# Two transformer blocks: stick-breaking attention, MLP, chunked attention, pooling, gated feed-forward

A Trainium2 kernel in Tile, and a series of changes to it. Each change is traced through the code, then its result is given.

The kernel passes 256 tokens through two blocks as one list of `units`, each a slab of weights with an `mm` and an `evac` function. At step i the loop loads the raw weights of unit i + 3 on the sync queue, splits those of unit i + 2 into high and low float32r parts on the scalar and vector engines, and runs the matmuls of unit i. Side work such as norms, attention and operand preparation is attached to the places A, B, C and E of a step by `at`, and delayed by counts of `clock` through `later`. Data lives in a ring of 50 SBUF slots and smaller tagged pools, and PSUM is two pools of four one-bank tiles. The framework derives slot releases and semaphore waits from the order in which the code traces writes and reads.

## The inputs

The reference program's inputs, by name, type and shape:

~~~text
x: float32 [1, 256, 2048]
positions: int32 [1, 256]
norm_mix: float32 [1, 2048]
norm_mlp: float32 [1, 2048]
final_norm: float32 [2048]
sb_w_qkv: float32 [1, 2048, 6144]
sb_w_o: float32 [1, 2048, 2048]
hg_w_in: float32 [0, 2048, 8192]
hg_lb_logits: float32 [1, 2048]
hg_g_norm: float32 [0, 128]
hg_w_o: float32 [0, 2048, 2048]
mla_w_dkv: float32 [0, 2048, 1344]
mla_q_norm: float32 [0, 768]
mla_kv_norm: float32 [0, 512]
mla_w_uq: float32 [0, 768, 3072]
mla_w_ukv: float32 [0, 512, 4096]
mla_w_o: float32 [0, 2048, 2048]
mlp_w1: float32 [1, 2048, 8192]
mlp_w2: float32 [1, 8192, 2048]
pre_mix_g_2: float32 [1, 2048]
w_in_2: float32 [1, 2048, 4096]
rel_bias_2: float32 [1, 8, 257]
pool_w_2: float32 [1, 4, 256, 256]
pool_scale_2: float32 [1, 1024]
w_o_2: float32 [1, 2048, 2048]
post_mix_g_2: float32 [1, 2048]
pre_ffn_g_2: float32 [1, 2048]
w_up_2: float32 [1, 2048, 11264]
conv_w_2: float32 [1, 3, 11264]
conv_b_2: float32 [1, 11264]
w_down_2: float32 [1, 5632, 2048]
post_ffn_g_2: float32 [1, 2048]
~~~

## The kernel

This version passes the check below.

~~~python
from contextlib import ExitStack
import concourse.bass as bass
import concourse.tile as tile
from concourse import mybir
from concourse._compat import with_exitstack
from concourse.masks import make_identity
F32 = mybir.dt.float32
F32R = mybir.dt.float32r
AF = mybir.ActivationFunctionType
ALU = mybir.AluOpType
AX = mybir.AxisListType
P = 128
T = 256
D = 2048
KD = D // P
NC = D // 512
HEADS1 = 16
HEADS2 = 8
NQ = 4
F2 = 5632
FC = 4
FT = F2 // P // FC
FTILES = 2 * FC * FT
EPS = 1e-6
RING = 50
GROUP = 8
BLK = 128
CHUNK = 64
HALVES = (slice(0, 256), slice(256, 512))
class Unit:
    def __init__(self, src, blocks, width, mm, evac):
        self.src = src
        self.blocks = blocks
        self.width = width
        self.mm = mm
        self.evac = evac
        self.acc = None
        self.halves = []
    def w(self, j):
        for a, b, hi, lo in self.halves:
            if a <= j < b:
                s = slice((j - a) * self.width, (j - a + 1) * self.width)
                return hi[:, s], lo[:, s]
        raise IndexError(j)
@with_exitstack
def tile_two_blocks(ctx: ExitStack, tc: tile.TileContext, xT, x_tok, w_q_k, w_v, w_o, w1, w2,
                    w_q_k2, w_u2, w_v2, w_pool, w_o2, w_up, w_down,
                    g_mix, vecs, g_fin, g_post, g_post2, rel, out):
    nc = tc.nc
    V, A, G, PE = nc.vector, nc.scalar, nc.gpsimd, nc.tensor
    const = ctx.enter_context(tc.tile_pool(name="const", bufs=1))
    wp = ctx.enter_context(tc.tile_pool(name="wp", bufs=3))
    ring = ctx.enter_context(tc.tile_pool(name="ring", bufs=RING))
    tmp = ctx.enter_context(tc.tile_pool(name="tmp", bufs=1))
    psa = ctx.enter_context(tc.tile_pool(name="psa", bufs=4, space=bass.MemoryType.PSUM))
    psx = ctx.enter_context(tc.tile_pool(name="psx", bufs=4, space=bass.MemoryType.PSUM))
    def slot(dt, name):
        return ring.tile([P, 512], dt, tag="slot", name=name)
    def t256(name):
        return tmp.tile([P, T], F32, tag="t256", name=name, bufs=10)
    def t384(name):
        return tmp.tile([P, 384], F32, tag="t384", name=name, bufs=6)
    def small(name):
        return tmp.tile([P, 8], F32, tag="small", name=name, bufs=10)
    def rbt(name):
        return tmp.tile([P, T], F32, tag="rb", name=name, bufs=2)
    def aux(name):
        return psx.tile([P, 512], F32, tag="aux", name=name)
    def accum(name):
        return psa.tile([P, 512], F32, tag="acc", name=name)
    units = []
    tasks = {}
    queue = {}
    late = {}
    hurried = set()
    clock = [0]
    st = {}
    def at(step, place, fn):
        tasks.setdefault((step, place), []).append(fn)
    def run(step, place):
        for fn in tasks.pop((step, place), []):
            fn()
    def later(n, fn):
        if st.get("now"):
            fn()
        else:
            queue.setdefault(clock[0] + n, []).append(fn)
    def hold(first, n, step=None, place="A"):
        for k in range(first, first + n):
            late[k] = (first + n if step is None else step, place)
    def hi_copy(dst, src, scale=1.0):
        A.activation(out=dst[:, 0:T], in_=src, func=AF.Copy, scale=scale)
    def lo_copy(dst, src):
        V.tensor_tensor(out=dst[:, T:2 * T], in0=src, in1=dst[:, 0:T].bitcast(F32), op=ALU.subtract)
    def lo_scaled(dst, src, g):
        V.scalar_tensor_tensor(out=dst[:, T:2 * T], in0=src, scalar=g,
                               in1=dst[:, 0:T].bitcast(F32), op0=ALU.mult, op1=ALU.subtract)
    def load(i):
        u = units[i]
        n = u.blocks * u.width
        u.raw = wp.tile([P, 2048], F32, tag="raw", name=f"raw{i}", bufs=3)
        nc.sync.dma_start(out=u.raw[:, 0:n], in_=u.src)
    def halves(i):
        u = units[i]
        b0 = (u.blocks + 1) // 2
        for a, b in ((0, b0), (b0, u.blocks)):
            hi = wp.tile([P, 1024], F32R, tag="hi", name=f"hi{i}_", bufs=6)
            lo = wp.tile([P, 1024], F32R, tag="lo", name=f"lo{i}_", bufs=6)
            u.halves.append((a, b, hi, lo))
            yield a * u.width, b * u.width, hi, lo
    def split(i, eng=V):
        raw = units[i].raw
        for a, b, hi, lo in halves(i):
            hi, lo = hi[:, 0:b - a], lo[:, 0:b - a]
            A.activation(out=hi, in_=raw[:, a:b], func=AF.Copy)
            yield lambda a=a, b=b, hi=hi, lo=lo: eng.tensor_tensor(
                out=lo, in0=raw[:, a:b], in1=hi.bitcast(F32), op=ALU.subtract)
    def block(u, j, op, first, last):
        hi, lo = u.w(j)
        if last:
            PE.matmul(u.acc[:, 0:T], lhsT=lo, rhs=op[:, 0:T], start=False, stop=False)
            PE.matmul(u.acc, lhsT=hi, rhs=op, start=False, stop=True)
        else:
            PE.matmul(u.acc, lhsT=hi, rhs=op, start=first, stop=False)
            PE.matmul(u.acc[:, 0:T], lhsT=lo, rhs=op[:, 0:T], start=False, stop=False)
    def features(u, ops, order=None, part=None):
        order = range(u.blocks) if order is None else order
        a, b = part or (0, len(order))
        n = len(order)
        if a == 0:
            u.acc = accum("acc")
        def lead(k):
            PE.matmul(u.acc, lhsT=u.w(order[k])[0], rhs=ops[order[k]], start=k == 0, stop=k == n - 1)
        def rest(k):
            PE.matmul(u.acc[:, 0:T], lhsT=u.w(order[k])[1], rhs=ops[order[k]][:, 0:T], start=False, stop=False)
        for g in range(a, b, GROUP):
            some = range(g, min(g + GROUP, b))
            for f in ((rest, lead) if b == n and some[-1] == n - 1 and g else (lead, rest)):
                for k in some:
                    f(k)
    def pair(i, ops, order, tail, mid=None, end=None):
        u, v = units[i], units[i + 1]
        n = len(order)
        features(u, ops, order, (0, n - tail))
        if mid:
            mid()
        features(v, ops, order, (0, n - tail))
        features(u, ops, order, (n - tail, n))
        features(v, ops, order, (n - tail, n))
        if end:
            end()
    def keep_warm(n):
        ps = aux("ps_warm")
        for _ in range(n):
            PE.matmul(ps[:, 0:P], lhsT=ones, rhs=ones, start=True, stop=True)
    def nothing(u):
        pass
    def tokens(some, accs, first, last, one_by_one):
        wide = [slice(0, 512)]
        todo = [(n, k, t, c) for n, (u, _) in enumerate(some) for k in range(u.blocks)
                for t in range(2) for c in (HALVES if len(accs) > 2 and t else wide)]
        if one_by_one:
            todo.sort(key=lambda x: (x[2], x[3].start))
        for n, k, t, c in todo:
            u, ops = some[n]
            hi, lo = u.w(k)
            xh = ops[k][:, t * P:(t + 1) * P]
            xl = ops[k][:, T + t * P:T + (t + 1) * P]
            acc = accs[2][:, c] if c.start else accs[t][:, c]
            PE.matmul(acc, lhsT=xh, rhs=hi[:, c], start=first and n == k == 0, stop=False)
            PE.matmul(acc, lhsT=xh, rhs=lo[:, c], start=False, stop=False)
            PE.matmul(acc, lhsT=xl, rhs=hi[:, c], start=False,
                      stop=last and n == len(some) - 1 and k == u.blocks - 1)
    def token_units(srcs, ops, evac, apart=0):
        accs = []
        at_k = 0
        i0, n = len(units), len(srcs)
        def mine(j, at_k):
            u = units[i0 + j]
            return u, [ops[at_k + k] for k in range(u.blocks)]
        for j, (src, nk) in enumerate(srcs):
            def mm(u, j=j, at_k=at_k):
                if j == 0:
                    accs.extend(accum("acc") for _ in range(3 if apart else 2))
                if j < n - apart:
                    tokens([mine(j, at_k)], accs, j == 0, j == n - 1, False)
                elif j == n - apart:
                    ks = [at_k + sum(x[1] for x in srcs[j:m]) for m in range(j, n)]
                    tokens([mine(j + m, k) for m, k in enumerate(ks)], accs, j == 0, True, True)
            def ev(u, j=j):
                if j == n - 1:
                    evac(accs)
            units.append(Unit(src, nk, 512, mm, ev))
            at_k += nk
    def whole(u):
        t = t256("half")
        A.activation(out=t, in_=u.acc[:, T:2 * T], func=AF.Copy)
        return t
    def squares(src, col):
        junk = slot(F32, "junk")[:, 0:src.shape[-1]]
        A.activation(out=junk, in_=src, func=AF.Square, accum_out=col)
    def root(src, dst):
        n = src.shape[-1]
        v = small("var")
        V.tensor_scalar(out=v[:, 0:n], in0=src, scalar1=1.0 / D, scalar2=EPS, op0=ALU.mult, op1=ALU.add)
        G.tensor_tensor(out=dst, in0=v[:, 0:n], in1=mhalf[:, 0:n], op=ALU.pow)
    def diag(col):
        dg = t256("diag")
        for t in range(2):
            V.tensor_scalar(out=dg[:, t * P:(t + 1) * P], in0=ident, scalar1=col[:, t:t + 1],
                            scalar2=None, op0=ALU.mult)
        return dg
    def spread(name):
        st[name] = rbt(name)
        ps = aux("ps_rb")
        PE.matmul(ps[:, 0:T], lhsT=ones, rhs=st[name + "_d"], start=True, stop=True)
        A.activation(out=st[name], in_=ps[:, 0:T], func=AF.Copy)
    def column_root(cols, dst):
        v = small("v")
        V.tensor_reduce(out=v[:, 0:1], in_=cols, axis=AX.X, op=ALU.add)
        root(v[:, 0:1], dst)
    def factor_of(c, rb, col):
        for t in range(2):
            column_root(c[:, 4 * t:4 * t + 4], c[:, 8 + t:9 + t])
        st[col] = c[:, 8:10]
        st[rb + "_d"] = diag(st[col])
    def columns(name):
        st[name] = const.tile([P, 16], F32, name=name)
        return st[name]
    resT = {}
    turned = {}
    def turn(n):
        for b in range(2):
            ps = aux("ps_turn")
            for t in range(2):
                for c in range(2):
                    f = 2 * b + c
                    PE.transpose(ps[:, c * T + t * P:c * T + (t + 1) * P],
                                 resT[n, t][:, f * P:(f + 1) * P], ident)
            turned[n, b] = ps
    def operands(ops, n, gain, order=(0, 1, 2, 3)):
        for f in order:
            m = 4 * n + f
            ops[m] = slot(F32R, "a")
            src, g = turned[n, f // 2][:, (f % 2) * T:(f % 2 + 1) * T], gains[gain][:, m:m + 1]
            hi_copy(ops[m], src, g)
            lo_scaled(ops[m], src, g)
    xin = []
    res = []
    def res_of(m):
        return res[m // 2][:, (m % 2) * T:(m % 2 + 1) * T]
    qk = {}
    zz = {}
    A1 = {}
    o1 = {}
    V1 = {}
    def evac_scaled(store, h, part, r):
        def f(u):
            if part == 0:
                store[h] = slot(F32, "qk")
            t = whole(u)
            def by_factor():
                V.tensor_tensor(out=store[h][:, part * T:(part + 1) * T], in0=t, in1=st[r], op=ALU.mult)
            def g():
                V.tensor_tensor(out=t, in0=u.acc[:, 0:T], in1=t, op=ALU.add)
                if r in st:
                    by_factor()
                else:
                    unscaled.append(by_factor)
            later(1, g)
        return f
    unscaled = []
    def scale_some(n):
        for fn in unscaled[0:n]:
            fn()
        del unscaled[0:n]
    def mm_start(u):
        for v in units[0:3]:
            v.acc = accum("acc") if v is not units[2] else aux("acc")
        for n in range(5):
            if n < 4:
                for v in units[0:3]:
                    for k in range(4 * n, 4 * n + 4):
                        PE.matmul(v.acc, lhsT=v.w(k)[0], rhs=xin[k], start=k == 0, stop=False)
            if n > 0:
                for v in units[0:3]:
                    for k in range(4 * n - 4, 4 * n):
                        PE.matmul(v.acc[:, 0:T], lhsT=v.w(k)[1], rhs=xin[k][:, 0:T], start=False, stop=k == KD - 1)
    def mm_spread(rb, ops):
        def f(u):
            features(u, ops, None, (0, KD // 2))
            spread(rb)
            features(u, ops, None, (KD // 2, KD))
        return f
    SPREAD1 = 7
    for h in range(HEADS1):
        for part in range(2):
            i = len(units)
            mm = (mm_start if i == 0 else nothing if i < 3 else
                  mm_spread("rb1", xin) if i == SPREAD1 else (lambda u: features(u, xin)))
            units.append(Unit(w_q_k[h, part], KD, BLK, mm, evac_scaled(qk, h, part, "rb1")))
    hold(0, 1, 2, "A")
    hold(1, 1, 2, "B")
    for t in range(2):
        at(2 + t, "B", lambda t=t: load_tokens(t))
        for n in range(NC):
            at(5 + t, ("ABCC", "BBCC")[t][n], lambda n=n, t=t: squares(resT[n, t], st["c1"][:, 4 * t + n:4 * t + n + 1]))
    at(4, "B", lambda: load_vectors())
    at(9, "C", lambda: prepare())
    at(SPREAD1, "A", lambda: factor_of(st["c1"], "rb1", "col1"))
    for k in range(4):
        at(SPREAD1 + 1 + k // 3, "ABC"[k % 3], lambda: scale_some(2))
    def sb_scores(h):
        ps = aux("ps_z")
        q, k = qk[h][:, 0:T], qk[h][:, T:2 * T]
        PE.matmul(ps[:, 0:T], lhsT=k[:, 0:P], rhs=q, start=True, stop=True)
        PE.matmul(ps[:, T:T + P], lhsT=k[:, P:T], rhs=q[:, P:T], start=True, stop=True)
        zz[h] = ps
    def later_only(ap, fill):
        d = ap[:, 0:384].rearrange("p (b q) -> p b q", b=3)[:, 0:3:2, :]
        G.affine_select(out=d, in_=d, pattern=[[0, 2], [1, P]], compare_op=ALU.is_gt,
                        fill=fill, base=0, channel_multiplier=-1)
    scale = float(P) ** -0.5
    def sb_chain(h):
        z, e = t384("z"), t384("e")
        V.tensor_scalar(out=z, in0=zz[h][:, 0:384], scalar1=scale, scalar2=None, op0=ALU.mult)
        V.scalar_tensor_tensor(out=e, in0=z, scalar=-1.0, in1=z, op0=ALU.mult, op1=ALU.min)
        zz[h] = (z, e)
        def a():
            A.activation(out=e, in_=e, func=AF.Exp)
            A.activation(out=e, in_=e, func=AF.Ln, bias=1.0)
            later(1, b)
        def b():
            V.scalar_tensor_tensor(out=e, in0=z, scalar=0.0, in1=e, op0=ALU.max, op1=ALU.add)
            later_only(e, 0.0)
            later(1, c)
        def c():
            hi, lo = slot(F32R, "sp_hi"), slot(F32R, "sp_lo")
            A.activation(out=hi[:, 0:384], in_=e, func=AF.Copy)
            zz[h] = (z, e, hi, lo)
            later(1, d)
        def d():
            _, _, hi, lo = zz[h]
            V.tensor_tensor(out=lo[:, 0:384], in0=e, in1=hi[:, 0:384].bitcast(F32), op=ALU.subtract)
        later(1, a)
    def sb_sums(h):
        z, sp, hi, lo = zz[h]
        ps = aux("ps_s")
        PE.matmul(ps[:, 0:384], lhsT=tri, rhs=hi[:, 0:384], start=True, stop=False)
        PE.matmul(ps[:, 0:384], lhsT=tri, rhs=lo[:, 0:384], start=False, stop=False)
        PE.matmul(ps[:, P:T], lhsT=ones, rhs=sp[:, T:384], start=False, stop=True)
        zz[h] = (z, ps)
    def sb_chain_c(h):
        z, ps = zz.pop(h)
        a = slot(F32, "A1")
        V.tensor_tensor(out=z, in0=z, in1=ps[:, 0:384], op=ALU.subtract)
        later_only(z, -1e30)
        A1[h] = a
        later(1, lambda: A.activation(out=a[:, 0:384], in_=z, func=AF.Exp))
    for h in range(HEADS1):
        s = max(2 * h, SPREAD1 - 1 + 3 * h // 2)
        at(s + 2, "E", lambda h=h: sb_scores(h))
        at(s + 3, "A", lambda h=h: sb_chain(h))
        at(s + 4, "E", lambda h=h: sb_sums(h))
        at(s + 5, "A", lambda h=h: sb_chain_c(h))
    def evac_values(vt, c, col):
        def f(accs):
            vt[c] = []
            for t in range(2):
                v = slot(F32, "V")
                A.activation(out=v, in_=accs[t], func=AF.Copy, scale=st[col][:, t:t + 1])
                vt[c].append(v)
        return f
    def attend(h, probs, vt, o):
        c, d = h // 4, (h % 4) * P
        ps = aux("ps_o")
        PE.matmul(ps[:, 0:T], lhsT=vt[c][0][:, d:d + P], rhs=probs[h][:, 0:T], start=True, stop=False)
        PE.matmul(ps[:, P:T], lhsT=vt[c][1][:, d:d + P], rhs=probs[h][:, T:384], start=False, stop=True)
        o[h] = ps
    def attend_out(h, o):
        t, ps = slot(F32R, "o"), o[h]
        hi_copy(t, ps[:, 0:T])
        later(1, lambda: lo_copy(t, ps[:, 0:T]))
        o[h] = t
    BV1 = len(units)
    for c in range(4):
        token_units([(w_v[c, j], 4) for j in range(4)], xin, evac_values(V1, c, "col1"))
    for c in range(3):
        for j in range(4):
            s = BV1 + 4 * c + 4 + j
            at(s, "E", lambda h=4 * c + j: attend(h, A1, V1, o1))
            at(s + 1, "A", lambda h=4 * c + j: attend_out(h, o1))
    a2 = {}
    a4 = {}
    def evac_residual(n, then=None):
        def f(accs):
            for t in range(2):
                V.tensor_tensor(out=resT[n, t], in0=accs[t], in1=resT[n, t], op=ALU.add)
            if then:
                later(1, lambda: then(n))
        return f
    def squares2(n):
        for t in range(2):
            squares(resT[n, t], st["c2"][:, 4 * t + n:4 * t + n + 1])
    BO1 = len(units)
    at(BO1, "A", lambda: columns("c2"))
    for j in range(4):
        at(BO1 + j // 2, "E", lambda h=12 + j: attend(h, A1, V1, o1))
        at(BO1 + j // 2 + 1, "A", lambda h=12 + j: attend_out(h, o1))
    for n in range(NC):
        token_units([(w_o[n, j], 4) for j in range(4)], o1, evac_residual(n, squares2))
        if n < NC - 1:
            at(len(units), "E", lambda n=n: turn(n))
            at(len(units) + 1, "A", lambda n=n: operands(a2, n, "mlp"))
    def last_turn(ops, gain, then):
        def f():
            turn(NC - 1)
            operands(ops, NC - 1, gain)
            then()
        return f
    hid = {}
    def evac_hidden(f):
        def g(u):
            t, w = whole(u), t256("sq_relu")
            def h():
                V.tensor_tensor(out=t, in0=u.acc[:, 0:T], in1=t, op=ALU.add)
                V.scalar_tensor_tensor(out=t, in0=t, scalar=0.0, in1=st["rb2"], op0=ALU.max, op1=ALU.mult)
                later(1, square)
            def square():
                A.activation(out=w, in_=t, func=AF.Square)
                hid[f] = slot(F32R, "hid")
                hi_copy(hid[f], w)
                later(1, lambda: lo_copy(hid[f], w))
            later(1, h)
        return g
    def pairs(first, ops, n, tail, mid=None, end=None):
        def f(m):
            if m == 0:
                return lambda u: pair(first, ops, list(range(n)), tail, mid, end)
            if m == 1:
                return nothing
            return lambda u: features(u, ops)
        hold(first, 2)
        hurried.add(first - 1)
        return f
    def last_sums(n):
        for t in range(2):
            r, w, i = resT[n, t], slot(F32, "w"), 4 * t + n
            st["normed", n, t] = w
            squares(r, st["c3"][:, i:i + 1])
            V.tensor_tensor(out=w, in0=r, in1=bc[n], op=ALU.mult)
            squares(w, st["c4"][:, i:i + 1])
    bc = []
    def broadcast(src):
        bc.clear()
        for n in range(NC):
            t = slot(F32, "gain")
            nc.gpsimd.dma_start(out=t, in_=src[:, n * 512:(n + 1) * 512])
            bc.append(t)
    for q in range(NQ):
        last = q == NQ - 1
        if q == 0:
            mm = pairs(len(units), a2, KD, 4, last_turn(a2, "mlp", lambda: factor_of(st["c2"], "rb2", "col2")),
                       lambda: spread("rb2"))
        else:
            mm = lambda f: (lambda u: features(u, a2))
        for f in range(KD):
            units.append(Unit(w1[q, f], KD, BLK, mm(f), evac_hidden(f)))
        if last:
            at(len(units), "A", lambda: (broadcast(g_fin), columns("c3"), columns("c4")))
        for n in range(NC):
            token_units([(w2[q, n, j], 4) for j in range(4)], hid, evac_residual(n, last_sums if last else None))
            if last and n < NC - 1:
                at(len(units), "E", lambda n=n: turn(n))
                at(len(units) + 1, "A", lambda n=n: operands(a4, n, "both"))
    B2 = len(units)
    def factor34():
        c, s, w = small("col34"), small("s4"), small("w4")
        for t in range(2):
            column_root(st["c3"][:, 4 * t:4 * t + 4], c[:, t:t + 1])
            V.tensor_reduce(out=s[:, t:t + 1], in_=st["c4"][:, 4 * t:4 * t + 4], axis=AX.X, op=ALU.add)
        st["col3"], st["col34"] = c, c[:, 4:6]
        V.tensor_tensor(out=c[:, 2:4], in0=c[:, 0:2], in1=c[:, 0:2], op=ALU.mult)
        V.tensor_tensor(out=w[:, 0:2], in0=s[:, 0:2], in1=c[:, 2:4], op=ALU.mult)
        root(w[:, 0:2], w[:, 2:4])
        V.tensor_tensor(out=c[:, 4:6], in0=c[:, 0:2], in1=w[:, 2:4], op=ALU.mult)
        st["rb34_d"] = diag(c[:, 4:6])
    def normed(n):
        for t in range(2):
            resT[n, t] = st.pop(("normed", n, t))
            A.activation(out=resT[n, t], in_=resT[n, t], func=AF.Copy, scale=st["col3"][:, t:t + 1])
    for n in range(NC):
        at(B2 + 4 + 2 * n, "B", lambda n=n: normed(n))
    qk2 = {}
    ss = {}
    P2 = {}
    o2 = {}
    V2 = {}
    mm = pairs(len(units), a4, KD, 4, last_turn(a4, "both", factor34), lambda: spread("rb34"))
    for h in range(HEADS2):
        for part in range(2):
            units.append(Unit(w_q_k2[h, part], KD, BLK, mm(2 * h + part), evac_scaled(qk2, h, part, "rb34")))
    def ca_scores(h):
        ps = aux("ps_s2")
        q, k = qk2[h][:, 0:T], qk2[h][:, T:2 * T]
        PE.matmul(ps[:, 0:P], lhsT=q[:, 0:P], rhs=k[:, 0:P], start=True, stop=True)
        PE.matmul(ps[:, P:384], lhsT=q[:, P:T], rhs=k, start=True, stop=True)
        b = tmp.tile([P, 384], F32, tag="bias", name="bias", bufs=2)
        nc.sync.dma_start(out=b, in_=rel[h])
        G.memset(b[0:CHUNK, CHUNK:P], -1e30)
        G.memset(b[0:CHUNK, P + 3 * CHUNK:384], -1e30)
        ss[h] = (ps, b)
    tiles = ((0, P), (P, 384))
    def ca_chain(h):
        ps, b = ss[h]
        s, c = t384("s"), small("mx")
        ss[h] = s
        V.scalar_tensor_tensor(out=s, in0=ps[:, 0:384], scalar=scale, in1=b, op0=ALU.mult, op1=ALU.add)
        for n, (x0, x1) in enumerate(tiles):
            V.tensor_reduce(out=c[:, n:n + 1], in_=s[:, x0:x1], axis=AX.X, op=ALU.max, negate=True)
        def e():
            for n, (x0, x1) in enumerate(tiles):
                A.activation(out=s[:, x0:x1], in_=s[:, x0:x1], func=AF.Exp, bias=c[:, n:n + 1],
                             accum_out=c[:, 2 + n:3 + n])
            later(1, f)
        def f():
            V.reciprocal(out=c[:, 4:6], in_=c[:, 2:4])
            for n, (x0, x1) in enumerate(tiles):
                V.tensor_scalar(out=s[:, x0:x1], in0=s[:, x0:x1], scalar1=c[:, 4 + n:5 + n],
                                scalar2=None, op0=ALU.mult)
        later(1, e)
    def ca_turn(h):
        s = ss[h]
        ps = aux("ps_pt")
        for n in range(3):
            PE.transpose(ps[:, n * P:(n + 1) * P], s[:, n * P:(n + 1) * P], ident)
        ss[h] = ps
    def ca_keep(h):
        p = slot(F32, "P2")
        A.activation(out=p[:, 0:384], in_=ss.pop(h)[:, 0:384], func=AF.Copy)
        P2[h] = p
    for h in range(HEADS2):
        s = B2 + max(2 * h, 1)
        at(s + 2, "E", lambda h=h: ca_scores(h))
        at(s + 3, "A", lambda h=h: ca_chain(h))
        at(s + 4, "E", lambda h=h: ca_turn(h))
        at(s + 5, "A", lambda h=h: ca_keep(h))
    BU = len(units)
    pooled = {}
    def counts():
        st["inv"] = []
        for n in range(2):
            iv = slot(F32, "inv")
            for k in range(2):
                w = 2 << (2 * n + k)
                V.memset(iv[:, k * T:(k + 1) * T], 1.0 / w)
                V.tensor_scalar(out=pos[:, 16:32], in0=pos[:, 0:16], scalar1=float(w), scalar2=None, op0=ALU.min)
                V.reciprocal(out=iv[:, k * T:k * T + 16], in_=pos[:, 16:32])
            st["inv"].append(iv)
    at(BU, "C", counts)
    def padded(name):
        return tmp.tile([P, 16 + T], F32, tag="pad", name=name, bufs=3)
    def evac_u(m):
        def f(u):
            g = m // 2
            t, x = whole(u), padded("u")
            G.memset(x[:, 0:16], 0.0)
            def sums():
                V.tensor_tensor(out=t, in0=u.acc[:, 0:T], in1=t, op=ALU.add)
                V.tensor_tensor(out=x[:, 16:16 + T], in0=t, in1=st["rb34"], op=ALU.mult)
                y = padded("y")
                G.tensor_tensor(out=y[:, 2:272], in0=x[:, 2:272], in1=x[:, 1:271], op=ALU.add)
                for k in range(1, g + 1):
                    w, sh = padded("w"), 1 << k
                    G.tensor_tensor(out=w[:, 2 * sh:272], in0=y[:, 2 * sh:272], in1=y[:, sh:272 - sh], op=ALU.add)
                    y = w
                mean = t256("mean")
                G.tensor_tensor(out=mean, in0=y[:, 16:272],
                                in1=st["inv"][g // 2][:, (g % 2) * T:(g % 2 + 1) * T], op=ALU.mult)
                G.tensor_tensor(out=mean, in0=mean, in1=x[:, 16:272], op=ALU.subtract)
                pooled[m] = slot(F32R, "pooled")
                def keep():
                    hi_copy(pooled[m], mean)
                    later(1, lambda: lo_copy(pooled[m], mean))
                later(3, keep)
            later(1, sums)
        return f
    for m in range(8):
        units.append(Unit(w_u2[m], KD, BLK, lambda u: features(u, a4), evac_u(m)))
    BV2 = len(units)
    token_units([(w_v2[0, j], 4) for j in range(4)], a4, evac_values(V2, 0, "col34"))
    def mm_pool(u):
        for g in range(4):
            ps = aux("ps_pool")
            for dt in range(2):
                half = ps[:, dt * T:(dt + 1) * T]
                for kt in range(2):
                    hi, lo = u.w(g * 4 + kt * 2 + dt)
                    op = pooled[2 * g + kt]
                    PE.matmul(half, lhsT=hi, rhs=op[:, 0:T], start=kt == 0, stop=False)
                    PE.matmul(half, lhsT=hi, rhs=op[:, T:2 * T], start=False, stop=False)
                    PE.matmul(half, lhsT=lo, rhs=op[:, 0:T], start=False, stop=kt == 1)
            for dt in range(2):
                m = 2 * g + dt
                half, by = ps[:, dt * T:(dt + 1) * T], gains["pool"][:, m:m + 1]
                o2[8 + m] = slot(F32R, "p")
                hi_copy(o2[8 + m], half, by)
                lo_scaled(o2[8 + m], half, by)
    units.append(Unit(w_pool, 16, BLK, mm_pool, nothing))
    token_units([(w_v2[1, j], 4) for j in range(4)], a4, evac_values(V2, 1, "col34"))
    BO2 = len(units)
    for h in range(8):
        s = BV2 + 4 + h if h < 4 else BO2
        at(s, "E", lambda h=h: attend(h, P2, V2, o2))
        at(s + 1, "A", lambda h=h: attend_out(h, o2))
    class Ordered:
        def __getitem__(self, k):
            return o2[(k + 8) % 16]
    mg = {}
    def evac_o2(n):
        def f(accs):
            if n == 0:
                st["c5"] = const.tile([P, 16], F32, name="c5")
            c = st["c5"]
            for t in range(2):
                mg[n, t] = slot(F32, "m")
                parts = [accs[1][:, HALVES[0]], accs[-1][:, HALVES[1]]]
                if n < NC - 1 or t == 0:
                    squares(accs[t], c[:, 4 * t + n:4 * t + n + 1])
                else:
                    for x, part in enumerate(parts):
                        squares(part, c[:, 7 + x:8 + x])
                if n == NC - 1:
                    column_root(c[:, 4 * t:4 + 5 * t], c[:, 9 + t:10 + t])
                if n == NC - 1 and t == 1:
                    join(2, 0)
                if n < NC - 1 or t == 0:
                    V.tensor_tensor(out=mg[n, t], in0=accs[t], in1=bc[n], op=ALU.mult)
                if n == NC - 1 and t == 0:
                    join(0, 0)
                    join(1, 0)
            st["last_m"] = parts
        return f
    def join(n, t):
        r = resT[n, t]
        V.scalar_tensor_tensor(out=r, in0=mg[n, t], scalar=st["c5"][:, 9 + t:10 + t], in1=r,
                               op0=ALU.mult, op1=ALU.add)
    at(BO2, "A", lambda: broadcast(g_post))
    for n in range(NC):
        token_units([(w_o2[n, j], 4) for j in range(4)], Ordered(), evac_o2(n), 1 if n == NC - 1 else 0)
    BF = len(units)
    a6 = {}
    def mm_first(u):
        three = units[BF:BF + 3]
        parts = split(BF + 2, G)
        c6 = columns("c6")
        def operands6(n):
            operands(a6, n, "ffn", (0, 2, 1, 3))
        def products(n, some):
            for k in (0, 2, 1, 3):
                for v in some:
                    block(v, 4 * n + k, a6[4 * n + k], n == k == 0, n == k == 3)
        for v in three:
            v.acc = accum("acc")
        two, third = three[0:2], three[2:3]
        keep_warm(9)
        join(0, 1)
        turn(0)
        join(1, 1)
        operands6(0)
        turn(1)
        next(parts)()
        products(0, two)
        join(2, 1)
        operands6(1)
        turn(2)
        next(parts)()
        products(1, two)
        for part, half in zip(st["last_m"], HALVES):
            V.tensor_tensor(out=mg[NC - 1, 1][:, half], in0=part, in1=bc[NC - 1][:, half], op=ALU.mult)
        join(3, 0)
        join(3, 1)
        products(0, third)
        operands6(2)
        turn(3)
        products(2, two)
        products(1, third)
        operands6(3)
        products(3, two[0:1])
        products(3, two[1:2])
        products(2, third)
        products(3, third)
        def squares6(n):
            for t in range(2):
                squares(resT[n, t], c6[:, 4 * t + n:4 * t + n + 1])
        for n in range(NC):
            at(BF + 1, "ABCC"[n], lambda n=n: squares6(n))
        at(BF + 2, "A", lambda: factor_of(c6, "rb6", "col6"))
    ff = {}
    gate = {}
    K_TANH = 0.7978845608028654
    def conv(u, n, then):
        t, c = whole(u), t256("c")
        def f():
            V.tensor_tensor(out=t, in0=u.acc[:, 0:T], in1=t, op=ALU.add)
            V.tensor_tensor(out=t, in0=t, in1=st["rb6"], op=ALU.mult)
            later(1, g)
        def g():
            A.activation(out=c, in_=t, func=AF.Identity, bias=cw[:, 4 * n + 3:4 * n + 4],
                         scale=cw[:, 4 * n + 2:4 * n + 3])
            later(1, h)
        def h():
            V.scalar_tensor_tensor(out=c[:, 1:T], in0=t[:, 0:T - 1], scalar=cw[:, 4 * n + 1:4 * n + 2],
                                   in1=c[:, 1:T], op0=ALU.mult, op1=ALU.add)
            V.scalar_tensor_tensor(out=c[:, 2:T], in0=t[:, 0:T - 2], scalar=cw[:, 4 * n:4 * n + 1],
                                   in1=c[:, 2:T], op0=ALU.mult, op1=ALU.add)
            later(1, lambda: then(c))
        later(1, f)
    def evac_gate(n, f):
        def then(c):
            s = t256("s")
            A.activation(out=s, in_=c, func=AF.Square)
            def a():
                V.tensor_scalar(out=s, in0=s, scalar1=0.044715 * K_TANH, scalar2=K_TANH, op0=ALU.mult, op1=ALU.add)
                G.tensor_tensor(out=s, in0=s, in1=c, op=ALU.mult)
                later(1, b)
            def b():
                A.activation(out=s, in_=s, func=AF.Tanh)
                later(1, d)
            def d():
                gate[f] = t256("gate")
                V.scalar_tensor_tensor(out=gate[f], in0=s, scalar=1.0, in1=c, op0=ALU.add, op1=ALU.mult)
            later(1, a)
        return lambda u: conv(u, n, then)
    def evac_up(n, f):
        def then(c):
            G.tensor_tensor(out=c, in0=gate.pop(f), in1=c, op=ALU.mult)
            def keep():
                ff[f] = slot(F32R, "ff")
                hi_copy(ff[f], c)
                later(1, lambda: lo_copy(ff[f], c))
            later(1, keep)
        return lambda u: conv(u, n, then)
    ya = {}
    def evac_down(fc, n):
        def f(accs):
            last = fc == FC - 1
            if last and n == 0:
                st["c7"] = const.tile([P, 16], F32, name="c7")
            for t in range(2):
                if fc == 0:
                    ya[n, t] = slot(F32, "y")
                    A.activation(out=ya[n, t], in_=accs[t], func=AF.Copy)
                    continue
                y = ya[n, t]
                if last and n == NC - 1 and t == 1:
                    c = st["c7"]
                    for x, half in enumerate(HALVES):
                        V.tensor_tensor(out=y[:, half], in0=accs[1 + x][:, half], in1=y[:, half], op=ALU.add)
                    for x, half in enumerate(HALVES):
                        squares(y[:, half], c[:, 7 + x:8 + x])
                    finish(t)
                    continue
                V.tensor_tensor(out=y, in0=accs[t], in1=y, op=ALU.add)
                if last:
                    c = st["c7"]
                    if n < NC - 1:
                        later(1, lambda y=y, t=t: squares(y, c[:, 4 * t + n:4 * t + n + 1]))
                        later(2, lambda y=y: V.tensor_tensor(out=y, in0=y, in1=bc[n], op=ALU.mult))
                    else:
                        squares(y, c[:, 4 * t + n:4 * t + n + 1])
                        finish(t)
        return f
    def finish(t):
        c = st["c7"]
        n = NC - 1
        column_root(c[:, 4 * t:4 + 5 * t], c[:, 9 + t:10 + t])
        V.tensor_tensor(out=ya[n, t], in0=ya[n, t], in1=bc[n], op=ALU.mult)
        for n in range(NC):
            y, r = ya[n, t], c[:, 9 + t:10 + t]
            if n == 0:
                A.activation(out=y, in_=y, func=AF.Copy, scale=r)
                G.tensor_tensor(out=y, in0=y, in1=resT[n, t], op=ALU.add)
            else:
                V.scalar_tensor_tensor(out=y, in0=y, scalar=r, in1=resT[n, t], op0=ALU.mult, op1=ALU.add)
        for n in (1, 2, 3, 0):
            nc.sync.dma_start(out=out[t * P:(t + 1) * P, n * 512:(n + 1) * 512], in_=ya[n, t])
    nth = 0
    for fc in range(FC):
        for f in range(FT):
            for part in range(2):
                n = part * FC * FT + fc * FT + f
                mm = (mm_first if nth == 0 else nothing if nth < 3 else
                      mm_spread("rb6", a6) if nth == 3 else (lambda u: features(u, a6)))
                units.append(Unit(w_up[n], KD, BLK, mm, (evac_up if part else evac_gate)(n, f)))
                nth += 1
        if fc == FC - 1:
            at(len(units), "A", lambda: broadcast(g_post2))
        for n in range(NC):
            w = w_down[fc, n]
            token_units([(w[:, a * 512:min(a + 4, FT) * 512], min(4, FT - a)) for a in range(0, FT, 4)],
                        ff, evac_down(fc, n), 2 if fc == FC - 1 and n == NC - 1 else 0)
    for n in range(4):
        hold(BF + n, 1, BF + 3 + n % 2, "C")
    gains = {}
    with tc.manual_schedule():
        g1 = const.tile([P, KD], F32, name="g1")
        A.dma_start(out=g1, in_=g_mix)
        for n in range(KD // 2):
            res.append(slot(F32, "res"))
        raw0 = [slot(F32, "raw0") for n in range(4)]
        for i in range(1, 4):
            units[i].raw = wp.tile([P, 2048], F32, tag="raw", name=f"raw{i}", bufs=3)
        ones = const.tile([P, P], F32, name="ones")
        V.memset(ones, 1.0)
        keep_warm(9)
        for m in (1, 2):
            A.dma_start(out=units[m].raw[:, 0:512], in_=units[m].src[:, 0:512])
        A.preload_act_table_set("natural_log_exp_and_others")
        for n in range(4):
            s = slice(n * 512, (n + 1) * 512)
            for m in range(3):
                if m < 2:
                    x = 2 * n + m
                    nc.sync.dma_start(out=res[x], in_=xT[:, x * 512:(x + 1) * 512])
                if n or not m:
                    nc.sync.dma_start(out=units[m].raw[:, s] if m else raw0[n], in_=units[m].src[:, s])
        nc.sync.dma_start(out=units[3].raw, in_=units[3].src)
        columns("c1")
        for n in range(NC):
            for t in range(2):
                resT[n, t] = slot(F32, "resT")
        vec = const.tile([P, 4 * KD + 8 + 4 * FTILES], F32, name="vec")
        for n, nm in enumerate(("mlp", "fin", "pre", "ffn")):
            gains[nm] = vec[:, n * KD:(n + 1) * KD]
        gains["mix"], gains["pool"] = g1, vec[:, 4 * KD:4 * KD + 8]
        cw = vec[:, 4 * KD + 8:4 * KD + 8 + 4 * FTILES]
        ident = const.tile([P, P], F32, name="ident")
        tri = const.tile([P, P], F32R, name="tri")
        tri32 = slot(F32, "tri32")[:, 0:P]
        mhalf = const.tile([P, 2], F32, name="mhalf")
        pos = const.tile([P, 32], F32, name="pos")
        posi = const.tile([P, 16], mybir.dt.int32, name="posi")
        both = const.tile([P, KD], F32, name="both")
        make_identity(nc, ident)
        G.memset(mhalf, -0.5)
        G.affine_select(out=tri32, in_=ones, pattern=[[-1, P]], compare_op=ALU.is_ge, fill=0.0,
                        base=0, channel_multiplier=1)
        V.tensor_copy(out=tri, in_=tri32)
        G.iota(posi, pattern=[[1, 16]], base=1, channel_multiplier=0)
        cut = [list(halves(i)) for i in range(3)]
        for n in range(4):
            rests = []
            for k in range(4 * n, 4 * n + 4):
                x = slot(F32R, "xin")
                hi_copy(x, res_of(k), g1[:, k:k + 1])
                lo_scaled(x, res_of(k), g1[:, k:k + 1])
                xin.append(x)
                for i in ((0,), (), (1,), (2,))[k % 4]:
                    _, _, hi, lo = cut[i][n // 2]
                    part = slice((n % 2) * 512, (n % 2 + 1) * 512)
                    raw = units[i].raw[:, n * 512:(n + 1) * 512] if i else raw0[n]
                    A.activation(out=hi[:, part], in_=raw, func=AF.Copy)
                    rests.append((raw, hi[:, part], lo[:, part]))
            for raw, hi, lo in rests:
                V.tensor_tensor(out=lo, in0=raw, in1=hi.bitcast(F32), op=ALU.subtract)
        gains["both"] = both
        def load_tokens(t):
            for n in range(NC):
                nc.sync.dma_start(out=resT[n, t], in_=x_tok[t * P:(t + 1) * P, n * 512:(n + 1) * 512])
        def load_vectors():
            nc.sync.dma_start(out=vec, in_=vecs)
        def prepare():
            up = cw[:, 2 * FTILES:4 * FTILES]
            V.tensor_scalar(out=up, in0=up, scalar1=0.5, scalar2=None, op0=ALU.mult)
            V.tensor_copy(out=pos[:, 0:16], in_=posi)
            V.tensor_tensor(out=both, in0=gains["fin"], in1=gains["pre"], op=ALU.mult)
        n = len(units)
        rest = None
        for i, u in enumerate(units):
            parts = iter(()) if i == 0 or i + 2 >= n or i + 2 == BF + 2 else split(i + 2)
            for p, place in enumerate("ABC"):
                clock[0] = 100 + 3 * i + p
                if rest:
                    rest()
                for fn in queue.pop(clock[0], []):
                    fn()
                for k in range(max(0, i - 4), i):
                    if late.get(k, (k + 1, "A")) == (i, place):
                        st["now"] = k in hurried
                        units[k].evac(units[k])
                        st["now"] = False
                run(i, place)
                if p == 0 and 0 < i < n - 3:
                    load(i + 3)
                rest = next(parts, None)
            u.mm(u)
            run(i, "E")
        units[n - 1].evac(units[n - 1])
def _blocks(w, kt, nt):
    return w.reshape(kt, P, nt, P).transpose(2, 1, 0, 3)
def _rows(w, kt, nc):
    return w.reshape(4, kt // 4, P, nc, 512).transpose(3, 0, 2, 1, 4)
def _gain(g):
    return g.reshape(-1, P).T
def kernel(**inputs):
    import numpy as np
    import concourse.bacc as bacc
    from concourse.bass_utils import run_bass_kernel_spmd as launch
    a = {k: np.asarray(v) for k, v in inputs.items()}
    x = a["x"][0]
    wq = a["sb_w_qkv"][0]
    wi = a["w_in_2"][0]
    aw = D // 2
    w2 = a["mlp_w2"][0].reshape(NQ, D, D)
    wo2 = a["w_o_2"][0]
    rb = a["rel_bias_2"][0]
    conv = np.concatenate([a["conv_w_2"][0], a["conv_b_2"][0][None]], 0)
    conv = conv.reshape(4, FTILES, P).transpose(2, 1, 0).reshape(P, -1)
    q, k = np.arange(P)[:, None], np.arange(T)[None, :]
    far = np.clip(np.concatenate([q - k[:, 0:P], q + P - k], 1), -128, 128) + 128
    arrays = {
        "xT": x.T.reshape(KD, P, T).transpose(1, 0, 2),
        "x_tok": x,
        "w_q_k": np.stack([_blocks(wq[:, 0:D], KD, 16), _blocks(wq[:, D:2 * D], KD, 16)], 1),
        "w_v": _rows(wq[:, 2 * D:], KD, 4),
        "w_o": _rows(a["sb_w_o"][0], KD, NC),
        "w1": _blocks(a["mlp_w1"][0], KD, 64).reshape(NQ, KD, P, KD, P),
        "w2": np.stack([_rows(w2[q], KD, NC) for q in range(NQ)]),
        "w_q_k2": np.stack([_blocks(wi[:, 0:aw], KD, 8), _blocks(wi[:, aw:2 * aw], KD, 8)], 1),
        "w_u2": _blocks(wi[:, 3 * aw:], KD, 8),
        "w_v2": _rows(wi[:, 2 * aw:3 * aw], KD, 2),
        "w_pool": a["pool_w_2"][0].reshape(4, 2, P, 256).transpose(2, 0, 1, 3),
        "w_o2": _rows(np.concatenate([wo2[aw:], wo2[:aw]], 0), KD, NC),
        "w_up": _blocks(a["w_up_2"][0], KD, FTILES),
        "w_down": a["w_down_2"][0].reshape(FC, FT, P, NC, 512).transpose(0, 3, 2, 1, 4),
        "g_mix": _gain(a["norm_mix"][0]),
        "vecs": np.concatenate([_gain(a["norm_mlp"][0]), _gain(a["final_norm"]), _gain(a["pre_mix_g_2"][0]),
                                _gain(a["pre_ffn_g_2"][0]), _gain(a["pool_scale_2"].reshape(-1)), conv], 1),
        "g_fin": np.broadcast_to(a["final_norm"], (P, D)),
        "g_post": np.broadcast_to(a["post_mix_g_2"][0], (P, D)),
        "g_post2": np.broadcast_to(a["post_ffn_g_2"][0], (P, D)),
        "rel": rb[:, far],
    }
    flat = {"xT": 0, "w_q_k": 2, "w_v": 2, "w_o": 2, "w1": 2, "w2": 3, "w_q_k2": 2, "w_u2": 1, "w_v2": 2,
            "w_pool": 0, "w_o2": 2, "w_up": 1, "w_down": 2}
    for name, lead in flat.items():
        w = arrays[name]
        arrays[name] = w.reshape(*w.shape[:lead], P, -1)
    arrays = {"in_" + k: np.ascontiguousarray(v) for k, v in arrays.items()}
    nc = bacc.Bacc("TRN2", target_bir_lowering=False, num_devices=1)
    args = [nc.dram_tensor(k, v.shape, mybir.dt.from_np(v.dtype), kind="ExternalInput").ap()
            for k, v in arrays.items()]
    out = nc.dram_tensor("out", (T, D), F32, kind="ExternalOutput").ap()
    with tile.TileContext(nc) as tc:
        tile_two_blocks(tc, *args, out)
    r = launch(nc, [arrays], core_ids=[0])
    return r.results[0]["out"].reshape(1, T, D)
~~~

## The check

Each version is built for the chip and then run in the instruction-level simulator with its race detector on. The run must end, and the outputs must be finite and agree with the reference within bounds. A version can fail by a data race (a PSUM bank conflict among them), a semaphore race, a deadlock, NaN or inf, wrong values, a read of memory that it has not written, or a refusal by the build. The simulator fills memory that was never written with NaN and refuses most reads of bytes that still belong to an earlier tile. Tile gives a tile its slot at its first write; tiles of one tag take their slots in the order in which the code first writes them, while other ready work may be reordered; a deadlock over slots is found when the kernel is built.

## Change 1, to the kernel above

~~~diff
--- before.py
+++ after.py
@@ -277,15 +277,8 @@
     def mm_start(u):
         for v in units[0:3]:
             v.acc = accum("acc") if v is not units[2] else aux("acc")
-        for n in range(5):
-            if n < 4:
-                for v in units[0:3]:
-                    for k in range(4 * n, 4 * n + 4):
-                        PE.matmul(v.acc, lhsT=v.w(k)[0], rhs=xin[k], start=k == 0, stop=False)
-            if n > 0:
-                for v in units[0:3]:
-                    for k in range(4 * n - 4, 4 * n):
-                        PE.matmul(v.acc[:, 0:T], lhsT=v.w(k)[1], rhs=xin[k][:, 0:T], start=False, stop=k == KD - 1)
+        for k, v in [(k, v) for v in units[0:3] for k in range(4)] + [(k, v) for k in range(4, KD) for v in units[0:3]]:
+            block(v, k, xin[k], k == 0, k == KD - 1)
     def mm_spread(rb, ops):
         def f(u):
             features(u, ops, None, (0, KD // 2))
~~~

The change replaces the grouped loops in `mm_start` with calls to `block`, taking four blocks of each unit in turn and then interleaving the units block by block. Two things are to be checked: whether each `v.acc` opens with one full-width `start=True` matmul and receives every high and low product once, and whether every `hi`, `lo` and `xin` tile is written before `block` reads it.

The new list has 3 × 4 pairs with `k` from 0 to 3, unit by unit, then 12 × 3 pairs with `k` from 4 to 15: 48 calls, one per block of each unit. For `k == 0`, `block` issues the `hi` matmul over all 512 columns with `start=first`, then `lo` on `u.acc[:, 0:T]`. For `k == KD - 1` it issues `lo`, then the full-width `hi` with `stop=True`. Each accumulator therefore gets one start, 16 high and 16 low products. The three are separate tiles of 512 fp32, one 2 KiB bank each, and by the Trainium skill's page on PSUM an opening matmul clears written-bits only in its own bank. Interleaving the units disturbs no sum.

In the prologue, each `n` appends four `xin` tiles, and `((0,), (), (1,), (2,))[k % 4]` names units 0, 1 and 2 once. `cut[i][n // 2]` with `part` covers 4 × 512 columns, all 16 blocks, and the `rests` loop fills `lo` in the same pass. All this is traced before unit 0's `u.mm(u)`, so every matmul waits for its operands.

Verdict: it passes the check.

Result: the version passed the check.

## Change 2, to the kernel above

~~~diff
--- before.py
+++ after.py
@@ -100,6 +100,9 @@
         n = u.blocks * u.width
         u.raw = wp.tile([P, 2048], F32, tag="raw", name=f"raw{i}", bufs=3)
         nc.sync.dma_start(out=u.raw[:, 0:n], in_=u.src)
+    def split_part(raw, hi, lo):
+        A.activation(out=hi, in_=raw, func=AF.Copy)
+        V.tensor_tensor(out=lo, in0=raw, in1=hi.bitcast(F32), op=ALU.subtract)
     def halves(i):
         u = units[i]
         b0 = (u.blocks + 1) // 2
@@ -259,21 +262,11 @@
             if part == 0:
                 store[h] = slot(F32, "qk")
             t = whole(u)
-            def by_factor():
-                V.tensor_tensor(out=store[h][:, part * T:(part + 1) * T], in0=t, in1=st[r], op=ALU.mult)
             def g():
                 V.tensor_tensor(out=t, in0=u.acc[:, 0:T], in1=t, op=ALU.add)
-                if r in st:
-                    by_factor()
-                else:
-                    unscaled.append(by_factor)
+                V.tensor_tensor(out=store[h][:, part * T:(part + 1) * T], in0=t, in1=st[r], op=ALU.mult)
             later(1, g)
         return f
-    unscaled = []
-    def scale_some(n):
-        for fn in unscaled[0:n]:
-            fn()
-        del unscaled[0:n]
     def mm_start(u):
         for v in units[0:3]:
             v.acc = accum("acc") if v is not units[2] else aux("acc")
@@ -292,24 +285,17 @@
             spread(rb)
             features(u, ops, None, (KD // 2, KD))
         return f
-    SPREAD1 = 7
     for h in range(HEADS1):
         for part in range(2):
             i = len(units)
             mm = (mm_start if i == 0 else nothing if i < 3 else
-                  mm_spread("rb1", xin) if i == SPREAD1 else (lambda u: features(u, xin)))
+                  mm_spread("rb1", xin) if i == 4 else (lambda u: features(u, xin)))
             units.append(Unit(w_q_k[h, part], KD, BLK, mm, evac_scaled(qk, h, part, "rb1")))
-    hold(0, 1, 2, "A")
-    hold(1, 1, 2, "B")
-    for t in range(2):
-        at(2 + t, "B", lambda t=t: load_tokens(t))
-        for n in range(NC):
-            at(5 + t, ("ABCC", "BBCC")[t][n], lambda n=n, t=t: squares(resT[n, t], st["c1"][:, 4 * t + n:4 * t + n + 1]))
-    at(4, "B", lambda: load_vectors())
-    at(9, "C", lambda: prepare())
-    at(SPREAD1, "A", lambda: factor_of(st["c1"], "rb1", "col1"))
-    for k in range(4):
-        at(SPREAD1 + 1 + k // 3, "ABC"[k % 3], lambda: scale_some(2))
+    hold(0, 4, 4, "C")
+    for n in range(NC):
+        at(2 + n // 2, "BC"[n % 2], lambda n=n: [squares(resT[n, t], st["c1"][:, 4 * t + n:4 * t + n + 1])
+                                                for t in range(2)])
+    at(4, "A", lambda: factor_of(st["c1"], "rb1", "col1"))
     def sb_scores(h):
         ps = aux("ps_z")
         q, k = qk[h][:, 0:T], qk[h][:, T:2 * T]
@@ -358,7 +344,7 @@
         A1[h] = a
         later(1, lambda: A.activation(out=a[:, 0:384], in_=z, func=AF.Exp))
     for h in range(HEADS1):
-        s = max(2 * h, SPREAD1 - 1 + 3 * h // 2)
+        s = max(2 * h, 3)
         at(s + 2, "E", lambda h=h: sb_scores(h))
         at(s + 3, "A", lambda h=h: sb_chain(h))
         at(s + 4, "E", lambda h=h: sb_sums(h))
@@ -814,8 +800,6 @@
         ones = const.tile([P, P], F32, name="ones")
         V.memset(ones, 1.0)
         keep_warm(9)
-        for m in (1, 2):
-            A.dma_start(out=units[m].raw[:, 0:512], in_=units[m].src[:, 0:512])
         A.preload_act_table_set("natural_log_exp_and_others")
         for n in range(4):
             s = slice(n * 512, (n + 1) * 512)
@@ -823,14 +807,15 @@
                 if m < 2:
                     x = 2 * n + m
                     nc.sync.dma_start(out=res[x], in_=xT[:, x * 512:(x + 1) * 512])
-                if n or not m:
-                    nc.sync.dma_start(out=units[m].raw[:, s] if m else raw0[n], in_=units[m].src[:, s])
+                nc.sync.dma_start(out=units[m].raw[:, s] if m else raw0[n], in_=units[m].src[:, s])
         nc.sync.dma_start(out=units[3].raw, in_=units[3].src)
         columns("c1")
         for n in range(NC):
             for t in range(2):
                 resT[n, t] = slot(F32, "resT")
+                nc.sync.dma_start(out=resT[n, t], in_=x_tok[t * P:(t + 1) * P, n * 512:(n + 1) * 512])
         vec = const.tile([P, 4 * KD + 8 + 4 * FTILES], F32, name="vec")
+        nc.sync.dma_start(out=vec, in_=vecs)
         for n, nm in enumerate(("mlp", "fin", "pre", "ffn")):
             gains[nm] = vec[:, n * KD:(n + 1) * KD]
         gains["mix"], gains["pool"] = g1, vec[:, 4 * KD:4 * KD + 8]
@@ -850,31 +835,22 @@
         G.iota(posi, pattern=[[1, 16]], base=1, channel_multiplier=0)
         cut = [list(halves(i)) for i in range(3)]
         for n in range(4):
-            rests = []
             for k in range(4 * n, 4 * n + 4):
                 x = slot(F32R, "xin")
                 hi_copy(x, res_of(k), g1[:, k:k + 1])
                 lo_scaled(x, res_of(k), g1[:, k:k + 1])
                 xin.append(x)
-                for i in ((0,), (), (1,), (2,))[k % 4]:
-                    _, _, hi, lo = cut[i][n // 2]
-                    part = slice((n % 2) * 512, (n % 2 + 1) * 512)
-                    raw = units[i].raw[:, n * 512:(n + 1) * 512] if i else raw0[n]
-                    A.activation(out=hi[:, part], in_=raw, func=AF.Copy)
-                    rests.append((raw, hi[:, part], lo[:, part]))
-            for raw, hi, lo in rests:
-                V.tensor_tensor(out=lo, in0=raw, in1=hi.bitcast(F32), op=ALU.subtract)
+                if k < 4 or k % 4 < 3:
+                    for i in ((0,), (), (), (1, 2))[k] if k < 4 else (k % 4,):
+                        _, _, hi, lo = cut[i][n // 2]
+                        s = slice((n % 2) * 512, (n % 2 + 1) * 512)
+                        q = slice(n * 512, (n + 1) * 512)
+                        split_part(units[i].raw[:, q] if i else raw0[n], hi[:, s], lo[:, s])
+        up = cw[:, 2 * FTILES:4 * FTILES]
+        V.tensor_scalar(out=up, in0=up, scalar1=0.5, scalar2=None, op0=ALU.mult)
+        V.tensor_copy(out=pos[:, 0:16], in_=posi)
+        V.tensor_tensor(out=both, in0=gains["fin"], in1=gains["pre"], op=ALU.mult)
         gains["both"] = both
-        def load_tokens(t):
-            for n in range(NC):
-                nc.sync.dma_start(out=resT[n, t], in_=x_tok[t * P:(t + 1) * P, n * 512:(n + 1) * 512])
-        def load_vectors():
-            nc.sync.dma_start(out=vec, in_=vecs)
-        def prepare():
-            up = cw[:, 2 * FTILES:4 * FTILES]
-            V.tensor_scalar(out=up, in0=up, scalar1=0.5, scalar2=None, op0=ALU.mult)
-            V.tensor_copy(out=pos[:, 0:16], in_=posi)
-            V.tensor_tensor(out=both, in0=gains["fin"], in1=gains["pre"], op=ALU.mult)
         n = len(units)
         rest = None
         for i, u in enumerate(units):
~~~

The change loads tokens and vectors in the prologue, moves the `rb1` spread to unit 4, evacuates the first four units at step 4, and scales directly in `g`. Two things are to be checked: whether `spread("rb1")` is traced before any `g` reads `st["rb1"]`, and whether the `acc` and `aux` slots suffice while `hold(0, 4, 4, "C")` keeps four units unevacuated.

`hold(0, 4, 4, "C")` puts the evacuation of units 0 to 3 at step 4, place C, where `clock[0]` is 100 + 12 + 2 = 114. `later(1, g)` queues each `g` for 115, place A of step 5. Between them stands `u.mm(u)` of unit 4, where `mm_spread("rb1", xin) if i == 4` calls `spread` and sets `st["rb1"]`. Its operand `st["rb1_d"]` comes from `factor_of` at step 4, place A, after the squares at steps 2 and 3 filled all eight columns of `c1`. Unit 4's own `g` falls at 116, so every `g` finds the factor.

The tag `acc` has four slots, taken by units 0, 1, 3 and 4; unit 2 uses `aux`. Unit 5 writes its accumulator in step 5's `u.mm(u)`, after unit 0's last reader at 115. In `aux`, `ps_warm`, unit 2's tile and `ps_rb` take three of four slots. Two `sb_scores` at `(5, "E")` need two more, and by then `ps_warm` and unit 2's tile have had their last accesses traced. No write waits on later work. The rewritten prologue loop still calls `split_part` once for each of units 0, 1 and 2 in each `n`, and the token and vector loads are traced before their readers.

Verdict: it passes the check.

Result: the version passed the check.

## Change 3, on top of change 2

~~~diff
--- before.py
+++ after.py
@@ -262,23 +262,26 @@
             if part == 0:
                 store[h] = slot(F32, "qk")
             t = whole(u)
+            def by_factor():
+                V.tensor_tensor(out=store[h][:, part * T:(part + 1) * T], in0=t, in1=st[r], op=ALU.mult)
             def g():
                 V.tensor_tensor(out=t, in0=u.acc[:, 0:T], in1=t, op=ALU.add)
-                V.tensor_tensor(out=store[h][:, part * T:(part + 1) * T], in0=t, in1=st[r], op=ALU.mult)
+                if r in st:
+                    by_factor()
+                else:
+                    unscaled.append(by_factor)
             later(1, g)
         return f
+    unscaled = []
+    def scale_some(n):
+        for fn in unscaled[0:n]:
+            fn()
+        del unscaled[0:n]
     def mm_start(u):
         for v in units[0:3]:
             v.acc = accum("acc") if v is not units[2] else aux("acc")
-        for n in range(5):
-            if n < 4:
-                for v in units[0:3]:
-                    for k in range(4 * n, 4 * n + 4):
-                        PE.matmul(v.acc, lhsT=v.w(k)[0], rhs=xin[k], start=k == 0, stop=False)
-            if n > 0:
-                for v in units[0:3]:
-                    for k in range(4 * n - 4, 4 * n):
-                        PE.matmul(v.acc[:, 0:T], lhsT=v.w(k)[1], rhs=xin[k][:, 0:T], start=False, stop=k == KD - 1)
+        for k, v in [(k, v) for v in units[0:3] for k in range(4)] + [(k, v) for k in range(4, KD) for v in units[0:3]]:
+            block(v, k, xin[k], k == 0, k == KD - 1)
     def mm_spread(rb, ops):
         def f(u):
             features(u, ops, None, (0, KD // 2))
~~~

The change rewrites `mm_start` as calls to `block` and lets `g` either run `by_factor` or append it to `unscaled`, with `scale_some` defined but no call to it added. Two things are to be checked: whether every `by_factor` runs before its `store[h]` is read, and whether each `v.acc` in `mm_start` gets its opening matmul first and all its products.

`g` calls `by_factor` when `r in st`. Units 0 to 3 are evacuated at clock 114, so their `g` runs at 115, place A of step 5, after unit 4's matmuls in step 4 called `spread("rb1")`. For `"rb34"`, unit `B2` runs `pair` with `lambda: spread("rb34")` as `end`, and `hold(first, 2)` delays units `B2` and `B2 + 1` to step `B2 + 2`. The test is true each time, and `unscaled` stays empty. Heads 0 and 1 have `s = max(2 * h, 3)` = 3 and are read at `(5, "E")`, after place A. For later heads unit 2h + 1 has its `g` at step 2h + 2, place B, before that step's E. `ca_scores(0)` runs at `B2 + 3`, and its `g` calls at `B2 + 2`, place B.

The list in `mm_start` has 12 + 36 = 48 pairs. `block` opens each `v.acc` at `k == 0` with a full-width `hi` matmul carrying `start=True`, and adds 16 `hi` and 16 `lo` products. Each accumulator is a bank of its own, and the prologue fills all operands before unit 0's `u.mm(u)`.

Verdict: it passes the check.

Result: the version passed the check.

## Change 4, on top of change 3

~~~diff
--- before.py
+++ after.py
@@ -262,21 +262,11 @@
             if part == 0:
                 store[h] = slot(F32, "qk")
             t = whole(u)
-            def by_factor():
-                V.tensor_tensor(out=store[h][:, part * T:(part + 1) * T], in0=t, in1=st[r], op=ALU.mult)
             def g():
                 V.tensor_tensor(out=t, in0=u.acc[:, 0:T], in1=t, op=ALU.add)
-                if r in st:
-                    by_factor()
-                else:
-                    unscaled.append(by_factor)
+                V.tensor_tensor(out=store[h][:, part * T:(part + 1) * T], in0=t, in1=st[r], op=ALU.mult)
             later(1, g)
         return f
-    unscaled = []
-    def scale_some(n):
-        for fn in unscaled[0:n]:
-            fn()
-        del unscaled[0:n]
     def mm_start(u):
         for v in units[0:3]:
             v.acc = accum("acc") if v is not units[2] else aux("acc")
~~~

The change removes `by_factor`, `unscaled` and `scale_some`, so that `g` in `evac_scaled` multiplies by `st[r]` at once. Two things are to be checked: whether `st["rb1"]` and `st["rb34"]` are set by `spread` before the first `g` that looks each up is run, and whether both halves of each `store[h]` are written before `sb_scores` and `ca_scores` read them.

`spread` assigns `st[name] = rbt(name)` and fills it from PSUM. For `"rb1"` it is called inside unit 4's `u.mm(u)`. Units 0 to 3 are evacuated at clock 114 by `hold(0, 4, 4, "C")`, and `later(1, g)` runs their `g` at 115, in step 5. Unit 4 follows at 116. For `"rb34"`, unit `B2` calls `spread` as the `end` of `pair`, and `hold(first, 2)` keeps units `B2` and `B2 + 1` until step `B2 + 2`, place A, so their `g` runs at place B. Each lookup of `st[r]` finds a written tile, and the branch taken in the version it starts from was always the direct one.

Units 2h and 2h + 1 write the halves `[0:T]` and `[T:2 * T]` of `store[h]`. For heads 0 and 1 both are written at step 5, place A, and `sb_scores` reads at `(5, "E")`. For h of 2 and above the second half is written at step 2h + 2, place B, and read at E of that step. `ca_scores(0)` reads at `B2 + 3`; its later heads read at `B2` + 2h + 2, E, after place B.

Verdict: it passes the check.

Result: the version passed the check.
